# A change to a kernel

A Trainium2 kernel in raw Bass. Each change is traced through the code before it is run; then its result is given, and at the end why.

## The inputs

From the reference program:

~~~python
D_MODEL = 1024
BATCH = 1
SEQ = 512
DEPTH = 1
DEC_BATCH = 1
DEC_SEQ = 1024
PAST_LEN = 128
H_RET = 8
DK_RET = 64
DV_RET = 64
RET_CHUNK = 128
H_MLA = 4
MLA_Q_RANK = 256
MLA_KV_RANK = 128
MLA_NOPE = 128
MLA_ROPE = 64
MLA_V = 128
Q_BLOCK = 128
ROPE_BASE = 10000.0
D_MIX = H_RET * DV_RET + H_MLA * MLA_V
D_IN = 2 * H_RET * DK_RET + 2 * H_RET * DV_RET + MLA_Q_RANK + MLA_KV_RANK + MLA_ROPE
N_GROUPS = 4
EXPERTS_PER_GROUP = 8
N_EXPERTS = N_GROUPS * EXPERTS_PER_GROUP
TOP_K = 2
D_EXPERT = 512
MOE_BLOCK = 128
EPS = 1e-6
kernel_name = 'hymba_retnet_mla_hmoe_encoder'
_drawn_inputs = setup_inputs
def setup_inputs(seed: int = 0) -> dict:
    key = jax.random.key(seed)
    ks = jax.random.split(key, 20)
    f32 = jnp.float32
    nrm = lambda k, shape, scale: jax.random.normal(k, shape, f32) * scale
    base_decay = -(5.0 + jnp.arange(H_RET, dtype=f32)) * math.log(2.0)
    return {
        'x_prompt': nrm(ks[0], (BATCH, SEQ, D_MODEL), 1.0),
        'x_sample': nrm(ks[1], (DEC_BATCH, DEC_SEQ, D_MODEL), 1.0),
        'g_mix': 1.0 + nrm(ks[2], (DEPTH, D_MODEL), 0.01),
        'w_in': nrm(ks[3], (DEPTH, D_MODEL, D_IN), D_MODEL ** -0.5),
        'ret_log_decay': base_decay[None, None, :] + nrm(ks[4], (DEPTH, 2, H_RET), 0.1),
        'ret_gn_g': 1.0 + nrm(ks[5], (DEPTH, H_RET * DV_RET), 0.01),
        'mla_q_norm_g': 1.0 + nrm(ks[6], (DEPTH, MLA_Q_RANK), 0.01),
        'w_q_up': nrm(ks[7], (DEPTH, MLA_Q_RANK, H_MLA * (MLA_NOPE + MLA_ROPE)), MLA_Q_RANK ** -0.5),
        'mla_kv_norm_g': 1.0 + nrm(ks[8], (DEPTH, MLA_KV_RANK), 0.01),
        'w_kv_up': nrm(ks[9], (DEPTH, MLA_KV_RANK, H_MLA * (MLA_NOPE + MLA_V)), MLA_KV_RANK ** -0.5),
        'w_out': nrm(ks[10], (DEPTH, D_MIX, D_MODEL), D_MIX ** -0.5),
        'g_ffn': 1.0 + nrm(ks[11], (DEPTH, D_MODEL), 0.01),
        'w_router_group': nrm(ks[12], (DEPTH, D_MODEL, N_GROUPS), D_MODEL ** -0.5),
        'w_router_expert': nrm(ks[13], (DEPTH, D_MODEL, N_EXPERTS), D_MODEL ** -0.5),
        'w_exp_gate': nrm(ks[14], (DEPTH, N_EXPERTS, D_MODEL, D_EXPERT), D_MODEL ** -0.5),
        'w_exp_up': nrm(ks[15], (DEPTH, N_EXPERTS, D_MODEL, D_EXPERT), D_MODEL ** -0.5),
        'w_exp_down': nrm(ks[16], (DEPTH, N_EXPERTS, D_EXPERT, D_MODEL), D_EXPERT ** -0.5),
        'g_final': 1.0 + nrm(ks[17], (D_MODEL,), 0.01),
    }
def setup_inputs(seed=0):
    import zlib
    import numpy as np
    out = dict(_drawn_inputs(seed))
    spreads = {}
    factors = {'g_mix': 3.03,
     'ret_gn_g': 5.763,
     'mla_q_norm_g': 8.0,
     'mla_kv_norm_g': 7.256,
     'g_ffn': 3.097,
     'g_final': 5.744}
    for name, (base, spread) in spreads.items():
        noise = np.random.default_rng([zlib.crc32(name.encode()), seed]).standard_normal(out[name].shape)
        drawn = base * np.exp(spread * noise) if base else spread * noise
        out[name] = __import__('jax').numpy.asarray(drawn.astype(out[name].dtype))
    for name, factor in factors.items():
        out[name] = (out[name] * factor).astype(out[name].dtype)
    return out
~~~

## The kernel

This version passes the check below. Parts that the changes do not touch are left out, as marked.

~~~python
from contextlib import ExitStack
import numpy as np
import concourse.bass as bass
from concourse import mybir
F32 = mybir.dt.float32
F32R = mybir.dt.float32r
BF16 = mybir.dt.bfloat16
I32 = mybir.dt.int32
U32 = mybir.dt.uint32
ALU = mybir.AluOpType
ACT = mybir.ActivationFunctionType
AX = mybir.AxisListType
P = 128
D = 1024
KD = D // P
SEQS = ((0, 4), (4, 8))
TILES = 12
TOK = TILES * P
HR, DR = 8, 64
RW = HR * DR
HM, NOPE, ROPE, VD = 4, 128, 64, 128
# ... lines 22 to 28 left out
class Steps:
    def __init__(self, eng, sem, per):
        self.eng, self.sem, self.per, self.base, self.n = eng, sem, per, 0, 0
    def begin(self, i):
        self.base, self.n = i * self.per, 0
    def end(self):
        assert self.n == self.per, (self.n, self.per)
    def done(self, ins):
        ins.then_inc(self.sem, 1)
        self.n += 1
    def settle(self):
        self.eng.wait_ge(self.sem, self.base + self.n)
    def chain(self, ins):
        self.done(ins)
        self.settle()
def pairs(eng, tiles, body):
    for half in (0, 1):
        body(0, half, False)
    with eng.Fori(1, tiles // 2 - 1) as r:
        for half in (0, 1):
            body(r, half, False)
    for half in (0, 1):
        body(tiles // 2 - 1, half, half == 1)
def settle_waits(eng, tick):
    eng.sem_inc(tick, 1)
def three_passes(pe, out, st_hi, st_lo, mv_hi, mv_lo, first, last):
    pe.matmul(out, st_hi, mv_hi, start=first, stop=False)
    pe.matmul(out, st_hi, mv_lo, start=False, stop=False)
    return pe.matmul(out, st_lo, mv_hi, start=False, stop=last)
def phase_sems(nc, ctx):
    sems = []
    def clear():
        nc.clear_and_free_semaphores(sems)
        nc.all_engine_barrier()
    ctx.callback(clear)
    return sems
def phase_sem(nc, sems, name):
    sems.append(nc.alloc_semaphore(name))
    return sems[-1]
def phase_project(nc, x_all, w_in, g_mix, g_q, g_kv, rope, ident_d, log_decay, gn_g, dist_d, index_d, span_d, mid, mixT, w_cat, absorb, shared):
    with ExitStack() as ctx:
        def sb(name, shape, dt=F32):
            return ctx.enter_context(nc.sbuf_tensor("a_" + name, shape, dt))
        sems = phase_sems(nc, ctx)
        def sem(name):
            return phase_sem(nc, sems, "a_" + name)
        N = TILES
# ... lines 76 to 115 left out
        bank = [ctx.enter_context(nc.psum_tensor(f"a_p{i}", [P, 512], F32)) for i in range(8)]
# ... lines 117 to 144 left out
        def last_of(t):
            return any(t == first + tiles - 1 for first, tiles in SEQS)
        def first_of(t):
            return any(t == first for first, _ in SEQS)
        scan_steps = []
        for first, tiles in SEQS:
            for t in range(first, first + tiles):
                if t > first and not last_of(t):
                    scan_steps.append((t, slice(0, DR), t, t + 1))
                if last_of(t):
                    scan_steps += [(t, slice(DR, P), i + 1, i) for i in range(t - 2, first - 1, -1)]
        TAIL = sum(1 for step in scan_steps if step[0] == N - 1)
        def states_ready(t):
            seq_end = next(first + tiles for first, tiles in SEQS if t < first + tiles)
            return 2 * sum(1 for step in scan_steps if step[0] < seq_end)
        block = ctx.enter_context(nc.Block())
        @block.sync
# ... lines 162 to 227 left out
        @block.gpsimd
# ... lines 229 to 256 left out
        @block.tensor
# ... lines 258 to 411 left out
        @block.scalar
        def _(act):
# ... lines 414 to 457 left out
            def tables():
# ... lines 459 to 464 left out
                nc.scalar.activation(dec[:], rate2[:], ACT.Exp, scale=-float(P))
# ... lines 466 to 571 left out
        @block.vector
        def _(dve):
# ... lines 574 to 588 left out
            def center(t):
# ... lines 590 to 593 left out
                nc.vector.tensor_reduce(vm[:], v3, AX.X, ALU.add).then_inc(s_vm, 1)
                dve.wait_ge(s_vm, t + 1)
                nc.vector.scalar_tensor_tensor(out=v3, in0=vm[:].unsqueeze(2).broadcast_to([P, HR, DR]),
                                               scalar=-1.0 / DR, in1=v3, op0=ALU.mult, op1=ALU.add).then_inc(s_vc, 1)
            def rotate(n, src):
# ... lines 599 to 610 left out
                if n < N:
                    return nc.vector.tensor_tensor(k_tok, part1[:], part2[:], ALU.add)
                a4, b4 = (y.unsqueeze(2).broadcast_to([P, HR, 2, DR]) for y in (a3, b3))
                return nc.vector.tensor_tensor(tok[:], a4, b4, ALU.add)
# ... lines 615 to 632 left out
            def scan(t, part):
# ... lines 634 to 636 left out
                for i in due:
# ... lines 638 to 650 left out
                    nc.vector.tensor_tensor(st[b][rows], st[b][rows], tmp, ALU.add).then_inc(s_scan, 1)
            def key_weights():
                dve.wait_ge(s_exps, 1)
                nc.vector.tensor_scalar(wk[:], wk[:], float(DR) ** -0.5, None, ALU.mult).then_inc(s_wk, 1)
            def decays():
                for h in range(HR):
# ... lines 657 to 660 left out
                    nc.vector.scalar_tensor_tensor(out=dmat[:, h % 2, h // 2, :], in0=dist[:, 1],
                                                   scalar=rate[:, 1, h:h + 1], in1=dtmp, op0=ALU.mult,
                                                   op1=ALU.add).then_inc(s_lin, 1)
                dve.wait_ge(s_dm, HR)
                nc.vector.tensor_scalar(dmat[:], dmat[:], float(DR) ** -0.5, None, ALU.mult).then_inc(s_wk, 1)
# ... lines 666 to 692 left out
            def latent(t):
# ... lines 694 to 715 left out
                nc.vector.tensor_tensor(both, kr1[:].unsqueeze(1).broadcast_to([P, 2, DR]),
                                        kr2[:].unsqueeze(1).broadcast_to([P, 2, DR]), ALU.add).then_inc(s_ctok, 1)
            def spread(t):
# ... lines 719 to 721 left out
                nc.vector.tensor_reduce(var[:], o_sb.rearrange("p (h d) -> p h d", h=HR), AX.X,
                                        ALU.add).then_inc(s_var, 1)
# ... lines 724 to 745 left out
            for first, tiles in SEQS:
                nc.vector.memset(st[first][0:DR], 0.0)
                nc.vector.memset(st[first + tiles - 1][DR:P], 0.0).then_inc(s_zero, 1)
# ... lines 749 to 795 left out
def out_piece(shared, table, k, c):
    first = table[k][c] * 512
    return shared[:, first:first + 512]
def phase_latent(nc, mid, w_cat, w_out, rope, ident_d, mixT, absorb, shared):
    SCALE = float(NOPE + ROPE) ** -0.5
    with ExitStack() as ctx:
        def sb(name, shape, dt=F32):
            return ctx.enter_context(nc.sbuf_tensor("c_" + name, shape, dt))
        sems = phase_sems(nc, ctx)
        def sem(name):
            return phase_sem(nc, sems, "c_" + name)
        ident = sb("ident", [P, P])
        angles = sb("angles", [P, TILES, 2, DR])
# ... lines 809 to 813 left out
        v_hi, v_lo = sb("v_hi", [P, TILES, P], F32R), sb("v_lo", [P, TILES, P], F32R)
# ... lines 815 to 840 left out
        s_q, s_qhi, s_qlo = sem("q"), sem("qhi"), sem("qlo")
# ... lines 842 to 871 left out
        block = ctx.enter_context(nc.Block())
        @block.sync
        def _(sp):
# ... lines 875 to 878 left out
            def load_out(i):
# ... lines 880 to 884 left out
                first = RW + i * P if i < HM else (i - HM) * P
                sp.dma_start(o_raw[i % 2], w_out[first:first + P, :]).then_inc(s_oraw[i % 2], 16)
# ... lines 887 to 898 left out
            for t in range(3, TILES):
# ... lines 900 to 922 left out
        @block.gpsimd
        def _(pool):
            for t in range(TILES):
# ... lines 926 to 934 left out
        @block.tensor
        def _(pe):
# ... lines 937 to 950 left out
            def queries(g):
# ... lines 952 to 963 left out
                ins.then_inc(s_q, 1)
# ... lines 965 to 1011 left out
            def scores(u):
                s, h, b, j = units[u]
                g = u // 4
                first, tiles = SEQS[s]
# ... lines 1016 to 1019 left out
                pe.wait_ge(s_clo, first + tiles)
                pe.wait_ge(s_zero, 1)
                q, qcols = slice(j * P, (j + 1) * P), slice(b * 512 + j * P, b * 512 + (j + 1) * P)
                for c in range(tiles // 4):
                    out = ps[u % 2][:, c * 512:(c + 1) * 512]
                    k = slice(first * P + c * 512, first * P + (c + 1) * 512)
# ... lines 1026 to 1041 left out
            def weigh(g, part):
                s, h, b = groups[g]
                first, tiles = SEQS[s]
# ... lines 1045 to 1050 left out
                for k in range(4 * part, 4 * part + 4):
                    ins = three_passes(pe, po[:], v_hi[:, first + k, :], v_lo[:, first + k, :],
# ... lines 1053 to 1111 left out
        @block.scalar
        def _(act):
# ... lines 1114 to 1127 left out
            def take_queries(g):
                act.wait_ge(s_q, g + 1)
# ... lines 1130 to 1149 left out
            def split_mix(k):
                act.wait_ge(s_oraw[k % 2], 16 * (k // 2 + 3))
                act.wait_ge(s_q, 11 if k == 0 else 12)
# ... lines 1153 to 1260 left out
        @block.vector
        def _(dve):
# ... lines 1263 to 1276 left out
            def rotate(n):
# ... lines 1278 to 1294 left out
                nc.vector.tensor_tensor(rot[:, n % 2, :, :, DR:2 * DR], part1, part2, ALU.add).then_inc(s_rot, 1)
# ... lines 1296 to 1396 left out
NE, NG, EPG = 32, 4, 8
FE = 512
ROWS = TILES * P
MORE = 2 * ROWS // (P + 1)
# ... lines 1401 to 1407 left out
SHARED_WORDS, SPLIT_WORDS, PLAIN_WORDS = 16384, 11264, 25536
class Map:
# ... lines 1410 to 1424 left out
    def add(self, shape, dt=F32):
# ... lines 1426 to 1431 left out
class Experts:
    def __init__(self, shared, split, plain, sem):
        halves = Map(split, 32 * KB)
        self.w_hi = [shared[:, m * 4096:(m + 1) * 4096] for m in range(3)]
        self.w_lo = [shared[:, 12288:16384], split[:, 0:4096], split[:, 4096:8192]]
        self.xT_hi, self.xT_lo = halves.add([P, D], F32R), halves.add([P, D], F32R)
        self.hT_hi, self.hT_lo = halves.add([P, FE], F32R), halves.add([P, FE], F32R)
        place = Map(plain, 84 * KB)
        self.raw = place.at([P, 3, 4096], F32, 0)
        self.y_sb = [place.at([P, D], F32, (48 + 4 * i) * KB) for i in range(2)]
        self.xg = [place.at([P, D], F32, (56 + 4 * i) * KB) for i in range(2)]
        self.act_g, self.h_sb = place.at([P, FE], F32, 80 * KB), place.at([P, FE], F32, 82 * KB)
        sb = place.add
        self.ident = sb([P, P])
        self.g_row, self.eps = sb([P, D]), sb([P, 1])
        self.lists = sb([P, NE, 2], I32)
        self.late = [sb([P, 2], I32) for _ in range(2)]
        self.code = [sb([P, 1], I32) for _ in range(2)]
        self.gate = [sb([P, 1]) for _ in range(2)]
# ... lines 1451 to 1462 stand in the diff
        cols = raw_span(j)
        eng.copy(self.w_hi[j // 2][:, cols], self.raw[:, j // 2, cols]).then_inc(self.s_whi[j], 1)
    def lower(self, eng, j, n):
        eng.wait_ge(self.s_whi[j], n + 1)
        cols = raw_span(j)
        eng.tensor_tensor(self.w_lo[j // 2][:, cols], self.raw[:, j // 2, cols],
                          self.w_hi[j // 2][:, cols].bitcast(F32), ALU.subtract).then_inc(self.s_wlo[j], 1)
def phase_mix(nc, block, sems, shared, split, plain, acc, ex, mixT, x_all, g_ffn, w_rg, w_re, ident_d, route_d, blocks_d, x_mid,
              h_rows, table, s_tick, s_tock, w_exp):
    with ExitStack() as ctx:
        def sem(name):
            return phase_sem(nc, sems, "d_" + name)
        halves, place = Map(split, 0), Map(plain, ex.end)
        sb = place.add
        blocks, n_pairs, raw = ex.blocks, ex.n_pairs, ex.raw
# ... lines 1478 to 1481 left out
        empty = place.at([P, NE * ROWS // P * 2], I32, 56 * KB)
        upto = place.at([P, MORE + AHEAD, NE], F32, 64 * KB)
        uses = place.at([P, MORE + AHEAD, NE], F32, 68 * KB)
        ident, g_row = ex.ident, ex.g_row
        route = sb([P, 2 * NE + 2 * P])
        e_id, e_grp = route[:, 0:NE], route[:, NE:2 * NE]
        before, ones = route[:, 2 * NE:2 * NE + P], route[:, 2 * NE + P:]
# ... lines 1489 to 1493 left out
        g8i, e8i = sb([P, 8], U32), sb([P, 8], U32)
        gf, ef = sb([P, 1]), sb([P, 2])
        mask, pen, lem = sb([P, NE]), sb([P, NE]), sb([P, NE])
        hot = sb([P, 3, NE])
        seen = sb([P, NE])
        prod = sb([P, NE])
        place_, spot = sb([P, 2]), sb([P, 2])
        spot_i = sb([P, 2, 2], I32)
        entry = sb([P, 2, 2, 2], I32)
# ... lines 1503 to 1508 stand in the diff
        po = [acc[:, 1024 * i:1024 * (i + 1)] for i in range(2)]
        pt = acc[:, 2048:3072]
        pr, pp = acc[:, 3072:3584], acc[:, 3584:4096]
        s_const, s_init, s_zero = sem("const"), sem("init"), sem("zero")
        s_in, s_xr = ([sem(f"{n}{i}") for i in range(2)] for n in ("in", "xr"))
        s_mhi, s_mlo, s_po, s_x2, s_sq, s_root, s_rstd, s_h = (
            sem(n) for n in ("mhi", "mlo", "po", "x2", "sq", "root", "rstd", "h"))
# ... lines 1516 to 1522 stand in the diff
            sp.dma_start(mx[:, 0, :], mixT[0]).then_inc(s_in[0], 16)
            sp.dma_start(xr[:, 0, :], x_all[0]).then_inc(s_xr[0], 16)
            sp.dma_start(ident[:], ident_d).then_inc(s_const, 16)
            sp.dma_start(route[:], route_d).then_inc(s_const, 16)
            sp.dma_start(g_row[:], g_ffn.partition_broadcast(P)).then_inc(s_const, 16)
            sp.dma_start(w_r[:, :, 0:NG], w_rg.rearrange("(p k) e -> p k e", k=KD)).then_inc(s_const, 16)
            sp.dma_start(w_r[:, :, NG:], w_re.rearrange("(p k) e -> p k e", k=KD)).then_inc(s_const, 16)
            sp.dma_start(blocks[:].rearrange("p a n -> p (a n)"), blocks_d).then_inc(s_const, 16)
            sp.dma_start(g_col[:], g_ffn.rearrange("(p k) -> p k", k=KD)).then_inc(s_const, 16)
            def tile(r, half, last):
                t = 2 * r + half
                if not last:
                    behind = not (isinstance(r, int) and r == 0 and half == 0)
                    if behind:
                        sp.wait_ge(s_mlo, t)
                        sp.wait_ge(s_const, 112)
                    sp.dma_start(mx[:, 1 - half, :], mixT[t + 1]).then_inc(s_in[1 - half], 16)
                    if behind:
# ... lines 1541 to 1548 stand in the diff
        @block.gpsimd
        def _(pool):
            nc.gpsimd.memset(eps[:], EPS).then_inc(s_init, 1)
            spare = empty[:].rearrange("p (m n a) -> p m n a", n=P, a=2)
            nc.gpsimd.iota(spare[:, :, :, 0], pattern=[[0, ROWS * NE // P // P], [1, P]], base=ROWS,
                           channel_multiplier=0)
            nc.gpsimd.iota(spare[:, :, :, 1], pattern=[[0, ROWS * NE // P // P], [0, P]], base=0,
# ... lines 1556 to 1561 stand in the diff
            pool.dma_start(table.rearrange("(p n) a -> p (n a)", p=P), empty[:]).then_inc(s_tab[1], 16)
            pool.wait_ge(s_tab[1], 16)
            def tile(r, half, last):
                t = 2 * r + half
                pool.wait_ge(s_x2, t + 1)
                settle_waits(pool, s_tick)
                pool.dma_start(x_mid[t], x2[:, half, :]).then_inc(s_keep[half], 16)
                pool.wait_ge(s_h, t + 1)
                settle_waits(pool, s_tick)
                pool.dma_start(h_rows[t], h_sb[:, half, :]).then_inc(s_keep[half], 16)
                if not (isinstance(t, int) and t == 0):
                    enter(t - 1, 1 - half)
            def enter(t, half):
                pool.wait_ge(s_spot, t + 1)
                settle_waits(pool, s_tick)
                for c in range(2):
                    pool.indirect_dma_start(out=table, out_offset=bass.IndirectOffsetOnAxis(
# ... lines 1579 to 1587 stand in the diff
            def project(t, half):
                pe.wait_ge(s_mlo, t + 1)
                pe.wait_ge(s_x2, t - 1 if not isinstance(t, int) else max(0, t - 1))
                for b in range(2):
                    for k in range(KD):
                        rows = slice(k * P, (k + 1) * P)
                        ins = three_passes(pe, po[half][:, b * 512:(b + 1) * 512], mT_hi[:, half, rows],
                                           mT_lo[:, half, rows], out_piece(shared, OUT_HI, k, b),
                                           out_piece(shared, OUT_LO, k, b), k == 0, k == KD - 1)
                ins.then_inc(s_po, 1)
            project(0, 0)
            pe.wait_ge(s_const, 112)
            def place_in_queue(t):
# ... lines 1601 to 1610 stand in the diff
                    for j in range(4):
                        k = 4 * b + j
                        ins = pe.transpose(pt[:, k * P:(k + 1) * P], x2[:, half, k:D:KD], ident[:])
                    ins.then_inc(s_ht, 1)
                if not (isinstance(t, int) and t == 0):
                    place_in_queue(t - 1)
                pe.wait_ge(s_htev, 2 * t + 2)
                pe.wait_ge(s_rev, t)
                if isinstance(t, int) and t == 0:
                    pe.wait_ge(s_wr, 1)
                for k in range(KD):
                    ins = pe.matmul(pr[:, 0:NG + NE], hT[:, k * P:(k + 1) * P], w_r[:, k, :],
# ... lines 1623 to 1629 stand in the diff
        def _(act):
            def split(t, r, half):
                act.wait_ge(s_in[half], 16 * (r + 1))
                act.wait_ge(s_po, t - 1 if not isinstance(t, int) else max(0, t - 1))
                nc.scalar.copy(mT_hi[:, half, :], mx[:, half, :]).then_inc(s_mhi, 1)
            split(0, 0, 0)
            split(1, 0, 1)
            act.wait_ge(s_init, 1)
            def take_turned(t):
                for b in range(2):
# ... lines 1640 to 1642 left out
            def tile(r, half, last):
# ... lines 1644 to 1651 left out
                if not (isinstance(r, int) and r == TILES // 2 - 1):
                    split(t + 2, r + 1, half)
# ... lines 1654 to 1657 left out
            pairs(act, TILES, tile)
            act.wait_ge(s_po, TILES)
            for j in range(4):
                ex.upper(nc.scalar, j, 0)
        @block.vector
        def _(dve):
            def split(t, half):
                dve.wait_ge(s_mhi, t + 1)
                nc.vector.tensor_tensor(mT_lo[:, half, :], mx[:, half, :], mT_hi[:, half, :].bitcast(F32),
                                        ALU.subtract).then_inc(s_mlo, 1)
            split(0, 0)
            dve.wait_ge(s_const, 112)
            nc.vector.tensor_tensor(w_r[:], w_r[:], g_col[:].unsqueeze(2).broadcast_to([P, KD, NG + NE]),
                                    ALU.mult).then_inc(s_wr, 1)
            nc.vector.memset(g8[:], -NEVER)
            nc.vector.memset(seen[:], 0.0)
            dve.wait_ge(s_init, 3)
# ... lines 1675 to 1681 stand in the diff
                for c in range(2):
                    nc.vector.tensor_tensor(pen[:] if c else prod[:], hot[:, c, :], pp[:, 0:NE], ALU.mult)
                queue_steps.chain(nc.vector.tensor_tensor(seen[:], seen[:], hot[:, 2, :], ALU.add))
# ... lines 1685 to 1692 stand in the diff
                                                                 in1=share[:, 0:1], op0=ALU.add, op1=ALU.mult))
                dve.wait_ge(s_tab[half], 16 * t)
                if again:
                    nc.vector.tensor_scalar(entry[:, half, :, 0], entry[:, half, :, 0], float(2 * P), None, ALU.add)
                nc.vector.reciprocal(entry_share[:, half, 0, 1:2], share[:, 1:2])
                queue_steps.chain(nc.vector.tensor_copy(spot_i[:, half, :], spot[:]))
                nc.vector.tensor_tensor(entry_share[:, half, 1, 1:2], entry_share[:, half, 0, 1:2], part[:, NG:],
                                        ALU.mult)
                nc.vector.tensor_copy(pen[:, 0:1], spot[:, 0:1]).then_inc(s_spot, 1)
                queue_steps.end()
            def tile(r, half, last):
                t = 2 * r + half
                steps.begin(t)
# ... lines 1706 to 1708 left out
                nc.vector.tensor_tensor(x2[:, half, :], po[half], xr[:, half, :], ALU.add).then_inc(s_x2, 1)
# ... lines 1710 to 1712 left out
                nc.vector.scalar_tensor_tensor(out=h_sb[:, half, :], in0=x2[:, half, :], scalar=rstd[:, 0:1],
                                               in1=g_row[:], op0=ALU.mult, op1=ALU.mult).then_inc(s_h, 1)
                if not (isinstance(r, int) and r == TILES // 2 - 1):
                    split(t + 2, half)
                if not (isinstance(t, int) and t == 0):
                    queue(t - 1, 1 - half, not (isinstance(t, int) and t == 1))
                dve.wait_ge(s_r, t + 1)
                steps.chain(nc.vector.tensor_scalar(g8[:, 0:NG], pr[:, 0:NG], rstd[:, 0:1], None, ALU.mult))
                settle_waits(dve, s_tock)
                steps.chain(nc.vector.max(g8max[:], g8[:]))
                settle_waits(dve, s_tock)
                steps.chain(nc.vector.max_index(g8i[:], g8max[:], g8[:]))
                steps.chain(nc.vector.tensor_copy(gf[:], g8i[:, 0:1]))
                steps.chain(nc.vector.tensor_scalar(mask[:], e_grp, gf[:, 0:1], None, ALU.is_equal))
# ... lines 1727 to 1729 left out
                steps.chain(nc.vector.tensor_scalar(pen[:], mask[:], 1.0, NEVER, ALU.subtract, ALU.mult))
                steps.chain(nc.vector.tensor_tensor(lem[:], lem[:], pen[:], ALU.add))
                settle_waits(dve, s_tock)
                steps.chain(nc.vector.max(e8[:], lem[:]))
                settle_waits(dve, s_tock)
                steps.chain(nc.vector.max_index(e8i[:], e8[:], lem[:]))
                steps.chain(nc.vector.tensor_copy(ef[:], e8i[:, 0:2]))
                for c in range(2):
                    ins = nc.vector.tensor_scalar(hot[:, c, :], e_id, ef[:, c:c + 1], None, ALU.is_equal)
                steps.chain(ins)
                nc.vector.tensor_tensor(hot[:, 2, :], hot[:, 0, :], hot[:, 1, :], ALU.add).then_inc(s_hot, 1)
                nc.vector.tensor_scalar(odds[:, 0:NG], g8[:, 0:NG], g8max[:, 0:1], None, ALU.subtract)
                nc.vector.tensor_tensor(odds[:, NG:], e8[:, 1:2], e8[:, 0:1], ALU.subtract).then_inc(s_odds, 1)
                steps.end()
            pairs(dve, TILES, tile)
# ... lines 1745 to 1751 stand in the diff
            dve.wait_ge(s_count, 1)
            tail.chain(nc.vector.tensor_scalar(many_i[:], pp[:, 0:NE], 1.0, 1.0, ALU.max, ALU.subtract))
            tail.chain(nc.vector.tensor_scalar(many_i[:], many_i[:], 7, None, ALU.logical_shift_right))
            tail.chain(nc.vector.tensor_copy(many[:], many_i[:]))
            tail.chain(nc.vector.tensor_tensor_scan(incl[:], ones[:, 0:NE], many[:], 0.0, ALU.mult, ALU.add))
            shape = [P, MORE + AHEAD, NE]
            tail.chain(nc.vector.tensor_tensor(upto[:], incl[:].unsqueeze(1).broadcast_to(shape),
                                               step_no[:].unsqueeze(2).broadcast_to(shape), ALU.is_le))
            nc.vector.tensor_reduce(who[:], upto[:], AX.X, ALU.add)
            tail.chain(nc.vector.tensor_tensor(uses[:], upto[:], many[:].unsqueeze(1).broadcast_to(shape), ALU.mult))
            nc.vector.tensor_reduce(gone[:], uses[:], AX.X, ALU.add)
            tail.chain(nc.vector.tensor_scalar(who[:], who[:], float(NE - 1), None, ALU.min))
            tail.chain(nc.vector.tensor_tensor(base[:], step_no[:], gone[:], ALU.subtract))
            tail.chain(nc.vector.tensor_scalar(base[:], base[:], 1.0, float(P), ALU.add, ALU.mult))
            nc.vector.tensor_copy(blocks[:, 0, NE:], who[0:1, :])
            nc.vector.tensor_scalar(blocks[:, 1, NE:], base[0:1, :], float(ROWS - P), None, ALU.min)
            tail.chain(nc.vector.tensor_scalar(many_i[:, 0:1], incl[:, NE - 1:NE], float(NE + 1), None, ALU.add))
# ... lines 1769 to 1776 stand in the diff
            return phase_sem(nc, sems, "e_" + name)
        ident, w_hi, w_lo, raw = ex.ident, ex.w_hi, ex.w_lo, ex.raw
        lists, late, code, xg, y_sb, gate = ex.lists, ex.late, ex.code, ex.xg, ex.y_sb, ex.gate
        xT_hi, xT_lo, act_g, h_sb = ex.xT_hi, ex.xT_lo, ex.act_g, ex.h_sb
        hT_hi, hT_lo, g_row, eps = ex.hT_hi, ex.hT_lo, ex.g_row, ex.eps
        ssq, root, rstd = ex.ssq, ex.root, ex.rstd
        blocks, n_pairs = ex.blocks, ex.n_pairs
        x_sum = [raw[:, t // 4, (t % 4) * D:(t % 4 + 1) * D] for t in range(TILES)]
        junk = act_g[:].bitcast(BF16)
        py, px = acc[:, 0:1024], acc[:, 2048:3072]
        pg, pu, ph = acc[:, 1024:1536], acc[:, 1536:2048], acc[:, 3072:3584]
        s_const = sem("const")
        s_raw, s_whi, s_wlo = ex.s_raw, ex.s_whi, ex.s_wlo
        s_xt, s_xhi, s_xlo = sem("xt"), sem("xhi"), sem("xlo")
        s_lists, s_copied, s_coded = sem("lists"), sem("copied"), sem("coded")
        s_late, s_xg, s_store = ([sem(f"{n}{i}") for i in range(2)] for n in ("late", "xg", "store"))
        s_gate, s_up, s_y = ex.s_gate, ex.s_up, ex.s_y
        s_silu, s_h, s_ht, s_hhi, s_hlo = (sem(n) for n in ("silu", "h", "ht", "hhi", "hlo"))
# ... lines 1795 to 1801 left out
        def each_block(eng, body):
            for half in range(2):
                body(0, half)
            eng.wait_ge(ex.s_pairs, 1)
# ... lines 1806 to 1808 left out
        @block.sync
        def _(sp):
            sp.wait_ge(s_normed, TILES)
            sp.dma_start(g_row[:], g_final.partition_broadcast(P)).then_inc(s_const, 16)
            def load(n, e, pieces):
                for j in pieces:
                    sp.wait_ge(s_wlo[j], n)
                    sp.dma_start(raw[:, j // 2, span(j)], w_exp[j // 2][e][:, span(j)]).then_inc(s_raw[j], 16)
            def expert(n):
                return n if isinstance(n, int) else sp.value_load(blocks[0:1, 0, bass.ds(n, 1)], min_val=0,
                                                                  max_val=NE - 1)
            def step(r, half):
                n = 2 * r + half
                if isinstance(r, int):
# ... lines 1823 to 1833 left out
            for j in range(6):
                sp.dma_start(raw[:, j // 2, span(j)].rearrange("p (t n) -> p t n", t=2),
                             x_mid[2 * j:2 * j + 2].rearrange("t p n -> p t n")).then_inc(s_xmid[j], 16)
            for t in range(TILES):
                sp.wait_ge(s_out, t + 1)
                sp.dma_start(out[t], x_sum[t]).then_inc(s_kept, 16)
            sp.wait_ge(s_kept, 16 * TILES)
        @block.gpsimd
        def _(pool):
            x_rows = x_mid.rearrange("t p n -> (t p) n")
            by_place = table.rearrange("(r x) a -> r (x a)", x=NE)
            def gather_rows(half, index):
                pool.indirect_dma_start(out=xg[half][:], out_offset=None, in_=h_rows,
                                        in_offset=bass.IndirectOffsetOnAxis(ap=index, axis=0),
                                        bounds_check=ROWS - 1, oob_is_err=False).then_inc(s_xg[half], 16)
            def add_rows(n, half, index):
                pool.wait_ge(s_ya, n + 1)
                pool.wait_ge(s_yd, n + 1)
                settle_waits(pool, s_tick)
                pool.indirect_dma_start(out=x_rows, out_offset=bass.IndirectOffsetOnAxis(ap=index, axis=0),
                                        in_=y_sb[half][:], in_offset=None, bounds_check=ROWS - 1,
                                        oob_is_err=False, compute_op=ALU.add).then_inc(s_store[half], 16)
            def list_late(half, n):
# ... lines 1857 to 1867 stand in the diff
                    pool.wait_ge(s_ya, n - 1)
                    pool.wait_ge(s_yd, n - 1)
                nc.gpsimd.tensor_copy(gate[half], lists[:, n, 1:2].bitcast(F32)).then_inc(s_copied, 1)
                pool.wait_ge(s_xt, 2 * n + 2)
                settle_waits(pool, s_tick)
                if n + 2 < NE - 2:
                    gather_rows(half, lists[:, n + 2, 0:1])
                else:
                    pool.wait_ge(ex.s_pairs, 1)
                    list_late(half, n + 2)
                    pool.wait_ge(s_late[half], 16)
                    settle_waits(pool, s_tick)
                    gather_rows(half, late[half][:, 0:1])
                if n >= 2:
                    pool.wait_ge(s_store[half], 16 * (n // 2))
                if n:
                    add_rows(n - 1, 1 - half, lists[:, n - 1, 0:1])
            nc.gpsimd.tensor_copy(code[1], lists[:, NE - 3, 0:1]).then_inc(s_coded, 1)
            pool.wait_ge(s_coded, 1)
            with pool.Fori(NE // 2 - 1, pair_count(pool)) as r:
                for half in range(2):
# ... lines 1889 to 1892 left out
                    settle_waits(pool, s_tick)
# ... lines 1894 to 1900 left out
                    settle_waits(pool, s_tick)
                    gather_rows(half, late[half][:, 0:1])
# ... lines 1903 to 1906 left out
        @block.tensor
        def _(pe):
# ... lines 1909 to 1913 left out
            def take_in(m, acc, n):
                for k in range(KD):
# ... lines 1916 to 1918 left out
                    ins = three_passes(pe, acc[:], xT_hi[:, rows], xT_lo[:, rows], w_hi[m][:, cols],
# ... lines 1920 to 1934 left out
            def turn_hidden(n):
                pe.wait_ge(s_h, n + 1)
# ... lines 1937 to 1943 left out
            def step(r, half):
                n = 2 * r + half
                pe.wait_ge(s_xlo, 2 * (n + 1))
                pe.wait_ge(s_h, n)
# ... lines 1948 to 1952 left out
                if isinstance(r, int) and n == 0:
# ... lines 1954 to 1961 left out
        @block.scalar
        def _(act):
            def split(j, n):
                ex.upper(nc.scalar, j, n)
# ... lines 1966 to 1975 left out
            def late(n, first):
                split(4, n)
                split(5, n)
                act.wait_ge(s_ht, n + 1)
                if not first:
                    act.wait_ge(s_y, n)
                nc.scalar.copy(hT_hi[:], ph[:]).then_inc(s_hhi, 1)
            def step(r, half):
                n = 2 * r + half
                again = not (isinstance(r, int) and n == 0)
                if again:
                    split(0, n)
                rows_hi(n)
                if again:
                    split(1, n)
                    split(2, n)
                    split(3, n)
                if isinstance(r, int):
# ... lines 1994 to 2006 left out
            for t in range(TILES):
# ... lines 2008 to 2014 left out
        @block.vector
        def _(dve):
            def split(j, n):
                ex.lower(nc.vector, j, n)
# ... lines 2019 to 2031 left out
            def hidden(n):
                dve.wait_ge(s_silu, n + 1)
                dve.wait_ge(s_up, n + 1)
                nc.vector.tensor_tensor(h_sb[:], act_g[:], pu[:], ALU.mult).then_inc(s_h, 1)
            def late(n):
                dve.wait_ge(s_hhi, n + 1)
                nc.vector.tensor_tensor(hT_lo[:], ph[:], hT_hi[:].bitcast(F32), ALU.subtract).then_inc(s_hlo, 1)
                split(4, n)
                split(5, n)
            def step(r, half):
                n = 2 * r + half
                again = not (isinstance(r, int) and n == 0)
                if again:
                    split(0, n)
                    hidden(n - 1)
                rows_lo(n)
                if again:
                    split(1, n)
# ... lines 2050 to 2055 stand in the diff
                        late(0)
                else:
                    take_y(n - 2, r - 1, half)
                    late(n - 1)
            each_block(dve, step)
            last = dve.value_load(n_pairs[0:1, 1:2], min_val=0, max_val=(NE + MORE + 1) // 2)
            hidden(2 * last + 1)
            take_y(2 * last, last, 0)
            late(2 * last + 1)
            take_y(2 * last + 1, last, 1)
            dve.wait_ge(s_const, 16)
            for t in range(TILES):
# ... lines 2068 to 2073 left out
def tables():
# ... lines 2075 to 2081 left out
    return {
        "rope": rope.reshape(TILES, P, 2, DR).astype(np.float32),
# ... lines 2084 to 2103 left out
def build(nc, d, out):
    def scratch(name, shape, dt=F32):
        return nc.dram_tensor("s_" + name, shape, dt, kind="Internal").ap()
    mid = scratch("mid", (TILES, P, M_W))
    mixT = scratch("mixT", (TILES, P, D))
    x_mid = scratch("x_mid", (TILES, P, D))
    h_rows = scratch("h_rows", (ROWS, D))
    table = scratch("table", (NE * ROWS, 2), I32)
    with ExitStack() as ctx:
        s_tick, s_tock = (ctx.enter_context(nc.semaphore(n)) for n in ("tick", "tock"))
        shared = ctx.enter_context(nc.sbuf_tensor("shared", [P, SHARED_WORDS], F32R))
        with nc.sbuf_tensor("absorb", [P, W_VT], F32) as absorb:
            phase_project(nc, d["x"], d["w_in"], d["g_mix"], d["g_q"], d["g_kv"], d["rope"], d["ident"], d["log_decay"],
                          d["gn_g"], d["dist"], d["index"], d["spans"], mid, mixT, d["w_cat"], absorb, shared)
            phase_latent(nc, mid, d["w_cat"], d["w_out"], d["rope"], d["ident"], mixT, absorb, shared)
        w_exp = [d[n].rearrange("e (p k) n -> e p (k n)", p=P) for n in ("w_gate", "w_up", "w_down")]
        sems = phase_sems(nc, ctx)
        split = ctx.enter_context(nc.sbuf_tensor("split", [P, SPLIT_WORDS], F32R))
        plain = ctx.enter_context(nc.sbuf_tensor("plain", [P, PLAIN_WORDS], F32))
# ... lines 2123 to 2133 stand in the diff
    nc = _bacc.Bacc("TRN2", target_bir_lowering=False, num_devices=1)
    x = np.concatenate([np.asarray(inputs["x_prompt"])[0], np.asarray(inputs["x_sample"])[0]], 0)
    arrays = {"x": x.reshape(TILES, P, D), "g_final": inputs["g_final"], **tables()}
    arrays.update({name: np.asarray(inputs[key])[0] for name, key in WEIGHTS.items()})
    arrays["w_cat"] = latent_weights(np.asarray(inputs["w_q_up"])[0], np.asarray(inputs["w_kv_up"])[0])
    arrays = {"in_" + name: np.ascontiguousarray(a) for name, a in arrays.items()}
    d = {name[3:]: nc.dram_tensor(name, a.shape, mybir.dt.from_np(a.dtype), kind="ExternalInput").ap()
         for name, a in arrays.items()}
    out = nc.dram_tensor("out", (TILES, P, D), F32, kind="ExternalOutput").ap()
    build(nc, d, out)
    r = _run(nc, [arrays], core_ids=[0])
    y = r.results[0]["out"].reshape(1, TILES * P, D)
    cut = SEQS[0][1] * P
    return y[:, :cut], y[:, cut:]
~~~

## The check

Each version is built for the chip and then run in the instruction-level simulator with its race detector on. The run must end, and the outputs must be finite and agree with the reference within bounds. A version can fail by a data race, a semaphore race, a deadlock, NaN or inf, wrong values, a read of memory that it has not written, or a refusal by the build. The simulator fills memory that was never written with NaN and refuses most reads of bytes that still belong to an earlier tile.

## Change 1, to the kernel above

~~~diff
--- before.py
+++ after.py
@@ -1451,12 +1451,13 @@
         self.ssq, self.root, self.rstd = sb([P, TILES]), sb([P, TILES]), sb([P, TILES])
         self.blocks = sb([1, 2, NBLK], I32)
         self.n_pairs = sb([1, 2], I32)
+        self.first = sb([P, 2], I32)
         self.end = place.next
         self.s_raw = [sem(f"raw{j}") for j in range(6)]
         self.s_whi = [sem(f"whi{j}") for j in range(6)]
         self.s_wlo = [sem(f"wlo{j}") for j in range(6)]
         self.s_gate, self.s_up, self.s_y = sem("gate"), sem("up"), sem("y")
-        self.s_pairs = sem("pairs")
+        self.s_pairs, self.s_first = sem("pairs"), sem("first")
     def upper(self, eng, j, n):
         eng.wait_ge(self.s_raw[j], 16 * (n + 1))
         eng.wait_ge((self.s_gate, self.s_up, self.s_y)[j // 2], n)
@@ -1503,6 +1504,8 @@
         entry_share = entry.bitcast(F32)
         odds, part = sb([P, NG + 1]), sb([P, NG + 1])
         share = sb([P, 2])
+        spots, match, places, row_id = sb([P, 2]), sb([P, 2, P]), sb([P, P]), sb([P, 1])
+        mine, found = sb([P, 2]), sb([P, 2])
         many_i, many, incl = sb([P, NE], I32), sb([P, NE]), sb([P, NE])
         step_no = sb([P, MORE + AHEAD])
         who, gone, base = (sb([P, MORE + AHEAD]) for _ in range(3))
@@ -1516,7 +1519,7 @@
         s_ht, s_htev, s_r, s_rev, s_hot, s_pp, s_spot = (sem(n) for n in ("ht", "htev", "r", "rev", "hot", "pp", "spot"))
         s_keep = [sem("keep0"), sem("keep1")]
         s_tab = [sem("tab0"), sem("tab1")]
-        s_steps, s_wr = sem("steps"), sem("wr")
+        s_steps, s_wr, s_match, s_matched = sem("steps"), sem("wr"), sem("match"), sem("matched")
         s_d, s_q, s_odds, s_part, s_count = sem("d"), sem("q"), sem("odds"), sem("part"), sem("count")
         @block.sync
         def _(sp):
@@ -1541,8 +1544,8 @@
                         sp.wait_ge(s_x2, t)
                         sp.wait_ge(s_const, 112)
                     sp.dma_start(xr[:, 1 - half, :], x_all[t + 1]).then_inc(s_xr[1 - half], 16)
-                if isinstance(r, int) and t in (1, TILES - 2):
-                    for j in range(3) if t == 1 else range(3, 6):
+                if isinstance(r, int) and t == 1:
+                    for j in range(6):
                         sp.dma_start(raw[:, j // 2, raw_span(j)],
                                      w_exp[j // 2][0][:, raw_span(j)]).then_inc(ex.s_raw[j], 16)
             pairs(sp, TILES, tile)
@@ -1556,6 +1559,10 @@
                            channel_multiplier=0).then_inc(s_zero, 1)
             nc.gpsimd.iota(entry[:, :, :, 0], pattern=[[-P, 2], [0, 2]], base=0,
                            channel_multiplier=1).then_inc(s_init, 1)
+            nc.gpsimd.iota(places[:], pattern=[[1, P]], base=1, channel_multiplier=0,
+                           allow_small_or_imprecise_dtypes=True)
+            nc.gpsimd.iota(row_id[:], pattern=[[0, 1]], base=-ROWS, channel_multiplier=1,
+                           allow_small_or_imprecise_dtypes=True)
             nc.gpsimd.iota(step_no[:], pattern=[[1, MORE + AHEAD]], base=0, channel_multiplier=0,
                            allow_small_or_imprecise_dtypes=True).then_inc(s_init, 1)
             pool.wait_ge(s_zero, 1)
@@ -1579,9 +1586,17 @@
                         ap=spot_i[:, half, c:c + 1], axis=0), in_=entry[:, half, c, :],
                         in_offset=None).then_inc(s_tab[half], 16)
             pairs(pool, TILES, tile)
-            enter(TILES - 1, 1)
             for half in range(2):
                 pool.wait_ge(s_keep[half], 16 * TILES)
+        def enter_last(pool):
+            pool.wait_ge(s_spot, TILES)
+            settle_waits(pool, s_tick)
+            for c in range(2):
+                pool.indirect_dma_start(out=table, out_offset=bass.IndirectOffsetOnAxis(
+                    ap=spot_i[:, 1, c:c + 1], axis=0), in_=entry[:, 1, c, :],
+                    in_offset=None).then_inc(s_tab[1], 16)
+        def entered(pool):
+            for half in range(2):
                 pool.wait_ge(s_tab[half], 16 * TILES + 16 * half)
         @block.tensor
         def _(pe):
@@ -1601,10 +1616,17 @@
                 pe.wait_ge(s_hot, t + 1)
                 pe.matmul(pp[:, 0:NE], before, hot[:, 2, :], start=True, stop=False)
                 pe.matmul(pp[:, 0:NE], ones, seen[:], start=False, stop=True).then_inc(s_pp, 1)
+            def match_places(t):
+                pe.wait_ge(s_match, t + 1)
+                for e in range(2):
+                    ins = pe.matmul(pp[:, 64 + e:65 + e], match[:, e, :], row_id[:], start=True, stop=True)
+                ins.then_inc(s_matched, 1)
             def tile(r, half, last):
                 t = 2 * r + half
                 if not last:
                     project(t + 1, 1 - half)
+                if not (isinstance(r, int) and r == 0):
+                    match_places(t - 2)
                 pe.wait_ge(s_x2, t + 1)
                 pe.wait_ge(s_htev, 2 * t)
                 for b in range(2):
@@ -1623,7 +1645,9 @@
                                     start=k == 0, stop=k == KD - 1)
                 ins.then_inc(s_r, 1)
             pairs(pe, TILES, tile)
+            match_places(TILES - 2)
             place_in_queue(TILES - 1)
+            match_places(TILES - 1)
             pe.wait_ge(s_spot, TILES + 1)
             pe.matmul(pp[:, 0:NE], ones, seen[:], start=True, stop=True).then_inc(s_count, 1)
         @block.scalar
@@ -1675,7 +1699,7 @@
             dve.wait_ge(s_tab[1], 16)
             split(1, 1)
             steps = Steps(dve, s_d, 11)
-            queue_steps = Steps(dve, s_q, 6)
+            queue_steps = Steps(dve, s_q, 9)
             def queue(t, half, again):
                 queue_steps.begin(t)
                 dve.wait_ge(s_pp, t + 1)
@@ -1685,8 +1709,21 @@
                 for c in range(2):
                     ins = nc.vector.tensor_reduce(place_[:, c:c + 1], pen[:] if c else prod[:], AX.X, ALU.add)
                 queue_steps.chain(ins)
+                nc.vector.tensor_scalar(spots[:], place_[:], 1.0, None, ALU.add)
                 queue_steps.chain(nc.vector.scalar_tensor_tensor(out=spot[:], in0=place_[:], scalar=float(NE),
                                                                  in1=ef[:], op0=ALU.mult, op1=ALU.add))
+                queue_steps.chain(nc.vector.tensor_scalar(mine[:], hot[:, 0, 0:2], spots[:, 0:1], None, ALU.mult))
+                queue_steps.chain(nc.vector.scalar_tensor_tensor(out=mine[:], in0=hot[:, 1, 0:2], scalar=spots[:, 1:2],
+                                                                 in1=mine[:], op0=ALU.mult, op1=ALU.add))
+                if isinstance(t, int) and t == 0:
+                    queue_steps.chain(nc.vector.memset(found[:], float(ROWS)))
+                else:
+                    dve.wait_ge(s_matched, t)
+                    nc.vector.tensor_tensor(found[:], found[:], pp[:, 64:66], ALU.add)
+                    queue_steps.chain(nc.vector.tensor_scalar(row_id[:], row_id[:], float(P), None, ALU.add))
+                for e in range(2):
+                    ins = nc.vector.tensor_scalar(match[:, e, :], places[:], mine[:, e:e + 1], None, ALU.is_equal)
+                ins.then_inc(s_match, 1)
                 dve.wait_ge(s_part, t + 1)
                 queue_steps.chain(nc.vector.tensor_reduce(share[:, 0:1], part[:, 0:NG], AX.X, ALU.add))
                 queue_steps.chain(nc.vector.scalar_tensor_tensor(out=share[:, 1:2], in0=part[:, NG:], scalar=1.0,
@@ -1745,7 +1782,9 @@
             queue(TILES - 1, 1, True)
             dve.wait_ge(s_spot, TILES)
             nc.vector.tensor_copy(prod[:, 0:1], spot[:, 0:1]).then_inc(s_spot, 1)
-            for j in range(4):
+            dve.wait_ge(s_matched, TILES)
+            nc.vector.tensor_tensor(ex.first[:], found[:], pp[:, 64:66], ALU.add).then_inc(ex.s_first, 1)
+            for j in range(2):
                 ex.lower(nc.vector, j, 0)
         def count_blocks(dve):
             tail = Steps(dve, s_steps, 0)
@@ -1769,8 +1808,9 @@
             tail.chain(nc.vector.tensor_scalar(many_i[:, 0:1], many_i[:, 0:1], 1, None, ALU.logical_shift_right))
             nc.vector.tensor_copy(n_pairs[:, 0:1], many_i[0:1, 0:1])
             nc.vector.tensor_scalar(n_pairs[:, 1:2], many_i[0:1, 0:1], -1.0, None, ALU.add).then_inc(ex.s_pairs, 1)
-        return s_h, count_blocks
-def phase_experts(nc, block, sems, split, plain, acc, ex, w_exp, h_rows, table, s_tick, x_mid, g_final, out, s_normed, count_blocks):
+        return s_h, count_blocks, enter_last, entered
+def phase_experts(nc, block, sems, split, plain, acc, ex, w_exp, h_rows, table, s_tick, x_mid, g_final, out, s_normed, count_blocks,
+                  enter_last, entered):
     KF = FE // P
     with ExitStack() as ctx:
         def sem(name):
@@ -1857,11 +1897,15 @@
                 row = pool.value_load(blocks[0:1, 1, bass.ds(n, 1)], min_val=0, max_val=ROWS - P)
                 e = pool.value_load(blocks[0:1, 0, bass.ds(n, 1)], min_val=0, max_val=NE - 1)
                 pool.dma_start(late[half][:], by_place[bass.ds(row, P), bass.ds(2 * e, 2)]).then_inc(s_late[half], 16)
+            pool.wait_ge(ex.s_first, 1)
+            settle_waits(pool, s_tick)
+            gather_rows(0, ex.first[:, 0:1])
+            enter_last(pool)
+            gather_rows(1, ex.first[:, 1:2])
+            entered(pool)
             pool.dma_start(lists.rearrange("p e a -> p (e a)"), by_place[0:P, :]).then_inc(s_lists, 16)
             pool.wait_ge(s_lists, 16)
             settle_waits(pool, s_tick)
-            for half in range(2):
-                gather_rows(half, lists[:, half, 0:1])
             for n in range(NE - 2):
                 half = n % 2
                 if n >= 2:
@@ -2050,6 +2094,8 @@
                     split(2, n)
                     split(3, n)
                 else:
+                    split(2, 0)
+                    split(3, 0)
                     count_blocks(dve)
                 if isinstance(r, int):
                     if n:
@@ -2123,11 +2169,11 @@
         ex = Experts(shared, split, plain, lambda name: phase_sem(nc, sems, "e_" + name))
         acc = ctx.enter_context(nc.psum_tensor("acc", [P, 4096], F32))
         block = ctx.enter_context(nc.Block())
-        s_normed, count_blocks = phase_mix(
+        s_normed, count_blocks, enter_last, entered = phase_mix(
             nc, block, sems, shared, split, plain, acc, ex, mixT, d["x"], d["g_ffn"], d["w_rg"], d["w_re"], d["ident"],
             d["route"], d["blocks"], x_mid, h_rows.rearrange("(t p) n -> t p n", p=P), table, s_tick, s_tock, w_exp)
         phase_experts(nc, block, sems, split, plain, acc, ex, w_exp, h_rows, table, s_tick, x_mid, d["g_final"], out,
-                      s_normed, count_blocks)
+                      s_normed, count_blocks, enter_last, entered)
 def kernel(**inputs):
     import concourse.bacc as _bacc
     from concourse.bass_utils import run_bass_kernel_spmd as _run
~~~

### Trace

1. Hunks in order.
- Experts: adds `first` [P,2] I32 and `s_first`.
- phase_mix: adds `spots`, `match` [P,2,P], `places`, `row_id`, `mine`, `found`, and `s_match`, `s_matched`.
- SP: all six `raw` loads of expert 0 are issued at t == 1.
- Pool: iotas into `places` and `row_id`.
- Pool: the last `enter` becomes `enter_last`, and the `s_tab` waits become `entered`.
- PE: `match_places` writes `pp[:, 64:66]`, in the bank of `pp[:, 0:NE]` (acc columns 3584 to 4095, bank 7).
- DVE: `queue_steps` goes from 6 to 9; `mine`, `found`, `row_id`, `match` and `ex.first` are written.
- DVE: `lower` for j = 2, 3 moves into phase_experts.
- Pool: the first two gathers index with `ex.first`.
- The remaining hunks pass the new names.

2. Space. Per partition the additions are 8 + 8 + 1024 + 512 + 4 + 8 + 8 = 1572 bytes in `plain`, which holds 25536 × 4 = 102144 bytes, with adds starting at 84 KB = 86016. `Map.add` and several allocations are left out, so the total cannot be formed.

3. Early raw loads. `raw` is [P,3,4096] F32 at offset 0, bytes 0 to 49152. Pieces 3 to 5 formerly loaded at t = 10. Does something in phase_mix alias that range? `empty`, `upto` and `uses` sit at 56, 64 and 68 KB, beyond 48 KB. The placement of `mx`, `xr`, `x2`, `h_sb`, `hT` (lines 1478 to 1481) is left out. The printed lines show no overlap.

4. Step count. The old chains are `seen`, the reduces, `spot`, two for `share`, and `spot_i`: 6. The new ones are two for `mine` and one in either branch of the `t == 0` test: 9, equal to `Steps(dve, s_q, 9)`.

5. Initial data. `places` and `row_id` are written by iotas without an increment, just before the `step_no` iota that increments `s_init`. DVE holds `dve.wait_ge(s_init, 3)` before the first queue. Both writes are partition-local on Pool and precede the third increment. PE reads `row_id` only after `s_match` ≥ 1, which follows that wait.

6. Values. Queue 0 leaves `row_id` at p − 1536 and sets `found` = 1536. Queue t adds 128, giving p + 128t − 1536 for `match_places(t)`. Column j of `match[:, e, :]` is 1 where `mine` = j + 1, that is where the token holds place j of expert e. An unrouted token has `mine` = 0 and matches nothing, since `places` starts at 1. Each place is taken once, so `found` ends as the row number, or 1536 for an empty place, which equals the `base=ROWS` filler of the table and exceeds `bounds_check=ROWS - 1`. All values are exact in fp32.

7. Deadlock? PE tile(t) runs project(t+1), match_places(t−2), the transposes, place_in_queue(t−1), the router. match_places(t−2) needs `s_match` ≥ t−1, from queue(t−2) in DVE tile(t−1), which needs `s_pp` ≥ t−1 from PE tile(t−1). Queue(t−1) waits on `s_matched` ≥ t−1, from PE tile(t), issued before place_in_queue(t−1). For t = 2: `s_match` ≥ 1 comes from queue(0), then queue(1) finds `s_matched` = 1. Tiles 2 to 11 give matches 0 to 9; the tail gives 10 and 11, so `s_matched` ends at 12 = TILES. No cycle forms.

8. `match` and `row_id` overwritten under PE? Queue(t) writes both after `dve.wait_ge(s_matched, t)`, which marks completion of match_places(t−1), the last reader. Queue 0 has no earlier reader.

9. Bank 7, match write against DVE reads. match_places(t) waits `s_match` ≥ t+1. In queue(t) the reads of `pp[:, 0:NE]` precede the first chain, and the read `tensor_tensor(found[:], found[:], pp[:, 64:66], ALU.add)` precedes the `row_id` chain, whose settle comes before the `match` writes that raise `s_match`. So PE's write follows both reads. The next read, in queue(t+1), waits `s_pp` ≥ t+2 and `s_matched` ≥ t+1. place_in_queue(t+1) waits `s_hot` ≥ t+2, raised later in the same DVE tile than queue(t). The `start=True` matmuls clear bits over the whole bank, but the Trainium skill, PSUM — Partial Sum Buffer, says data stay, and no group is open across them: place_in_queue's two matmuls are adjacent. Columns 64 and 65 survive until read.

10. Bank 7 at the tail. DVE order after queue(11):
- `dve.wait_ge(s_spot, TILES)`
- `tensor_copy(prod[:, 0:1], spot[:, 0:1]).then_inc(s_spot, 1)`, making `s_spot` 13
- `dve.wait_ge(s_matched, TILES)`
- `tensor_tensor(ex.first[:], found[:], pp[:, 64:66], ALU.add)`

PE order: `match_places(TILES - 1)`, `pe.wait_ge(s_spot, TILES + 1)`, `pe.matmul(pp[:, 0:NE], ones, seen[:], start=True, stop=True)`. Does anything order the count matmul against the `ex.first` read? The matmul waits only on `s_spot` ≥ 13, raised before that read is issued. The read waits only on `s_matched` ≥ 12, raised by the matmul before the count matmul. PE never waits on `s_first`, and DVE waits on `s_count` only in count_blocks, later. Both instructions are released by nearly the same events. The write covers columns 0 to 31 and the read columns 64 and 65, on all 128 partitions of bank 7. The same PSUM page states that a TensorE write and a VectorE read in one bank and quadrant collide even at disjoint columns, and that guarding must go by bank. This pair is unordered on every schedule.

11. Same-engine neighbours on DVE. `spots` is written after the reduce chain and read two instructions later, after the `spot` chain settles. `mine` is chained twice. `found` is written before the `row_id` chain, read a full queue later. `match` reads `mine` after its chain. `ex.first` is an fp32 add with an int32 SBUF output and one PSUM input, which is a legal operand mix.

12. Pool tail. The `s_keep` waits for 192 remain before the gathers, so `h_rows` has landed. `gather_rows(0, ...)` follows `wait_ge(ex.s_first, 1)` and a settle. `enter_last` waits `s_spot` ≥ 12. `s_tab[0]` ends at 6 × 32 = 192 and `s_tab[1]` at 16 + 192 = 208, matching `entered`, which precedes the `lists` load. `xg` at 56 to 64 KB overlaps `empty`, whose table DMA Pool awaited with `s_tab[1]` ≥ 16. `s_xg` still gets 16 per half.

13. Moved splits. `lower(2, 0)` and `lower(3, 0)` wait `s_whi[j]` ≥ 1, raised by ACT's `upper` for j in 0 to 3 after `s_po` ≥ 12. They run once in step n = 0 after `rows_lo(0)`, whose body is left out; the `s_wlo` counts are unchanged.

14. Weighing. Counts, values and deadlock checks close. The one printed fault is step 10: the count matmul into bank 7 and the `ex.first` read of bank 7 have no ordering either way, whatever the schedule. The bytes are disjoint, so the fault shows only as a bank conflict; values would otherwise be right. Space and the aliasing of `raw` rest on omitted lines. The forecast is a data race in the form of a PSUM bank conflict at the tail of phase_mix.

Verdict before the run: it fails with a data race (chance of passing: 30 in 100).

### Result

The version failed with a data race.

~~~text
PsumBankConflict: PSUM bank conflict (core 0): PE WRITE(acc) and the earlier DVE READ(acc) both use PSUM bank 7, partitions 0-31, and nothing orders them: the earlier instruction is DVE instruction #1256 and engine PE is only synchronized with DVE instructions through #1255.
Prior Instruction I-9592 : DVE TensorTensor wait:S[d_matched]>=12 out=[dt.int32@plain_set+22952:[[25536, 128], [1, 2]]] in=[dt.float32@plain_set+24896:[[25536, 128], [1, 2]], dt.float32@acc_set+3648:[[4096, 128], [1, 2]]] op=AluOpType.add  update:S[e_first]++1
Current Instruction I-8869 :  PE Matmult wait:S[d_spot]>=13 out=[dt.float32@acc_set+3584:[[4096, 128], [1, 32]]] in=[dt.float32@plain_set+24368:[[25536, 128], [1, 32]], dt.float32@plain_set+23152:[[25536, 128], [1, 128]]] start_tensor_calc=True stop_tensor_calc=True tile_size=(128, 128) tile_position=(0, 0)  update:S[d_count]++1
~~~

## Trying a fix

Step 10 found this fault. DVE #1256 is the `ex.first` add, raising `e_first`; PE's count matmul, released by `d_spot` at 13, is ordered only through #1255. A repair must make that matmul wait for `ex.s_first`; an address change inside bank 7 would not suffice.

~~~diff
--- before.py
+++ after.py
@@ -1650,4 +1650,5 @@
             match_places(TILES - 1)
             pe.wait_ge(s_spot, TILES + 1)
+            pe.wait_ge(ex.s_first, 1)
             pe.matmul(pp[:, 0:NE], ones, seen[:], start=True, stop=True).then_inc(s_count, 1)
         @block.scalar
~~~

The add raises `ex.s_first` on completion, so the count matmul follows its read of bank 7. No cycle forms: the add needs only `s_matched` at 12, raised by `match_places(TILES - 1)` before the new wait. No count or space changes, and Pool's wait on the same semaphore is unaffected. The remaining risk is a second fault in the early gathers or the moved `lower` calls, parts of which rest on left-out lines. Chance of passing: 88 in 100.

The patched version passed the check.

The run confirms that the new wait removes the conflict and exposes no second fault; the patched version was not run on a chip. The patch cures the fault. It gives up only the freedom of the count matmul to run before or beside the `ex.first` add. The try says that a repair must make the matmul wait for `ex.s_first`; that is too strong. The `s_matched` wait and that add could instead stand before the `tensor_copy` that raises `s_spot` to 13.

## Why change 1 failed

The rule comes from the Trainium skill, PSUM — Partial Sum Buffer: two engines in one bank and quadrant must be ordered, even at disjoint columns.

In the kernel before the change the count matmul was safe, because every DVE read of `pp` either preceded that last `s_spot` increment or followed `dve.wait_ge(s_count, 1)`.

A chip would be harmed when the two overlap in time: the skill gives status 1004 and mostly wrong reads, here gather indices in `ex.first` (not run).

The trace in hindsight. Step 10 decided it, and it holds. Step 6 has one false clause, which does not matter to the outcome: the table's filler is not 1536 everywhere. Its iota steps by 1 over `[1, P]`, so it runs from 1536 to 1663. Each of these values, like the 1536 in `found`, exceeds `bounds_check=ROWS - 1`.

Steps 2, 3 and 13 rested on left-out lines: `Map.add`, the placement of `mx`, `xr`, `x2`, and `rows_lo`. The patched version keeps those allocations, the six `raw` loads at t == 1 and the moved splits, so these doubts close for the simulator, not for the chip. The trace named no second fault, and the run showed none.

To carry over. When a change adds an access to a PSUM bank, list every access by another engine to the same bank and quadrant, the one-off tail included, and check that each is ordered against the new one, in one direction or the other. Here a wait on the increment of an instruction that stands before the new read did not cover that read.
